# A change to a kernel

A Trainium2 kernel in raw Bass. Each change is traced through the code before it is run; then its result is given, and at the end why.

## The inputs

From the reference program:

~~~python
D_MODEL = 1024
BATCH = 1
SEQ = 256
DEPTH = 1
CONV_CH = 512
CONV_WIDTH = 31
N_HEADS = 8
HEAD_DIM = 64
ATTN_W = N_HEADS * HEAD_DIM
MOBA_BLOCK = 256
MOBA_TOPK = 3
Q_CHUNK = 128
N_EXPERTS = 32
TOP_K = 4
D_FF = D_MODEL
SWIGLU_LIMIT = 7.0
SWIGLU_ALPHA = 1.702
MOE_ROWS = 256
N_IN = 2 * CONV_CH + 3 * ATTN_W + 2 * D_MODEL
EPS = 1e-6
kernel_name = "hybrid_conformer_moba_moe_block"
_drawn_inputs = setup_inputs
def setup_inputs(seed: int = 0) -> dict:
    key = jax.random.key(seed)
    ks = jax.random.split(key, 20)
    L, D, C, A, E, F = DEPTH, D_MODEL, CONV_CH, ATTN_W, N_EXPERTS, D_FF
    n = jax.random.normal
    f32 = jnp.float32
    return {
        "x": n(ks[0], (BATCH, SEQ, D), f32),
        "norm1_g": 1.0 + 0.01 * n(ks[1], (L, D), f32),
        "w_in": n(ks[2], (L, D, N_IN), f32) * D ** -0.5,
        "b_gates": 0.01 * n(ks[3], (L, 2 * D), f32),
        "conv_dw": n(ks[4], (L, CONV_WIDTH, C), f32) * CONV_WIDTH ** -0.5,
        "conv_dw_b": 0.01 * n(ks[5], (L, C), f32),
        "conv_ln_g": 1.0 + 0.01 * n(ks[6], (L, C), f32),
        "conv_ln_b": 0.01 * n(ks[7], (L, C), f32),
        "w_conv_out": n(ks[8], (L, C, D), f32) * C ** -0.5,
        "q_norm_g": 1.0 + 0.01 * n(ks[9], (L, HEAD_DIM), f32),
        "k_norm_g": 1.0 + 0.01 * n(ks[10], (L, HEAD_DIM), f32),
        "w_attn_out": n(ks[11], (L, A, D), f32) * A ** -0.5,
        "w_out": n(ks[12], (L, D, D), f32) * D ** -0.5,
        "norm2_g": 1.0 + 0.01 * n(ks[13], (L, D), f32),
        "w_router": n(ks[14], (L, D, E), f32) * D ** -0.5,
        "b_router": 0.01 * n(ks[15], (L, E), f32),
        "w_up_gate": n(ks[16], (L, E, D, 2 * F), f32) * D ** -0.5,
        "b_up_gate": 0.01 * n(ks[17], (L, E, 2 * F), f32),
        "w_down": n(ks[18], (L, E, F, D), f32) * F ** -0.5,
        "b_down": 0.01 * n(ks[19], (L, E, D), f32),
    }
def setup_inputs(seed=0):
    import zlib
    import numpy as np
    out = dict(_drawn_inputs(seed))
    spreads = {}
    factors = {'norm1_g': 2.987,
     'b_gates': 8.0,
     'conv_dw_b': 8.72,
     'conv_ln_g': 68.217,
     'conv_ln_b': 76.35,
     'q_norm_g': 22.674,
     'k_norm_g': 8.0,
     'b_router': 10.332,
     'b_up_gate': 25.768,
     'b_down': 95.153,
     'norm2_g': 12.052}
    for name, (base, spread) in spreads.items():
        noise = np.random.default_rng([zlib.crc32(name.encode()), seed]).standard_normal(out[name].shape)
        drawn = base * np.exp(spread * noise) if base else spread * noise
        out[name] = __import__('jax').numpy.asarray(drawn.astype(out[name].dtype))
    for name, factor in factors.items():
        out[name] = (out[name] * factor).astype(out[name].dtype)
    return out
~~~

## The kernel

This version passes the check below. Parts that the changes do not touch are left out, as marked.

~~~python
import concourse.bass as bass
from concourse import mybir
from contextlib import ExitStack
F32 = mybir.dt.float32
F32R = mybir.dt.float32r
I32 = mybir.dt.int32
U32 = mybir.dt.uint32
ALU = mybir.AluOpType
ACT = mybir.ActivationFunctionType
AX = mybir.AxisListType
P = 128
T = 256
MT = T // P
D = 1024
KD = D // P
# ... lines 16 to 21 left out
E = 32
TOPK = 4
# ... lines 24 to 27 left out
SLOTS = 32
# ... lines 29 to 31 left out
ITEMS = TOPK * T // SLOTS + E
T_FIRST, T_EXPERT, T_TILE, T_ORDER = 0, E + 1, E + 1 + ITEMS, E + 1 + 2 * ITEMS
T_LEAD = T_ORDER + E
TABLE = T_LEAD + 1
# ... lines 36 to 38 left out
DOWNS = 1
# ... lines 40 to 43 left out
def hybrid_block(nc, x, norm1_g, w_in, b_gates, conv_dw, conv_dw_b, conv_ln_g, conv_ln_b, w_conv_out,
# ... lines 45 to 47 left out
    with ctx:
# ... lines 49 to 64 left out
        REG_M = sb("reg_m", [P, 1280])
        REG_R = sb("reg_r", [P, 1152])
# ... lines 67 to 104 left out
        rows = REG_R[0:30, 512:640]
# ... lines 106 to 109 left out
        past = REG_R[0:E, 1024:1024 + ITEMS]
        ACT_A, ACT_B, ACT_C = [REG_M[:, 256 * i:256 * i + 256] for i in range(3)]
        actT = REG_R[:, 896:1152].rearrange("p (r s) -> p r s", r=KD)
        XT = REG_R[:, 0:KD * SLOTS].rearrange("p (k s) -> p k s", k=KD)
# ... lines 114 to 118 left out
        wr = REG_M[:, 0:KD * E].rearrange("p (k e) -> p k e", k=KD)
        ident = sb("ident", [P, P])
        tri = REG_M[:, 768:768 + P]
        ones = REG_M[:, 896:896 + P]
        iota = sb("iota", [P, T + 1])
        par = sb("par", [P, 30])
        g1c = sb("g1c", [P, KD])
        g2c = sb("g2c", [P, KD])
        dwT = REG_M[:, 256:256 + KC * TAPS].rearrange("p (c w) -> p c w", c=KC)
        epst = sb("epst", [P, 1])
        st = sb("st", [P, 24])
# ... lines 130 to 139 left out
        ev = REG_M[:, 380:380 + MT * E].rearrange("p (m e) -> p m e", m=MT)
        parts = REG_R[:, 0:MT * P].rearrange("p (m t) -> p m t", m=MT)
        top = REG_M[:, 633:633 + 16 * MT].rearrange("p (m a j) -> p m a j", m=MT, a=2)
        gt4 = REG_M[:, 444:444 + MT * TOPK].rearrange("p (m j) -> p m j", m=MT)
        gate = sb("gate", [P, MT, E])
        msk = REG_M[:, 452:452 + MT * E].rearrange("p (m e) -> p m e", m=MT)
        pos = sb("pos", [P, MT, E])
        steps_over = REG_M[0:E, 548:548 + MAX_TILES]
        wide = REG_M[0:E, 556:556 + 1]
        key = REG_M[0:E, 557:557 + 4]
        turn = REG_M[0:E, 561:561 + 1]
        before = REG_M[0:E, 562:562 + E]
        at_turn = REG_M[0:E, 594:594 + E + 1]
        exp_col = REG_M[0:E, 630:630 + 3]
        by_turn = REG_M[0:E, 627:627 + 2]
        later = REG_M[0:E, 629:629 + 1]
        cum = sb("cum", [1, TABLE], I32)
        pick = sb("pick", [P, E])
# ... lines 158 to 160 left out
        bup = sb("bup", [P, 512])
        sel = sb("sel", [P, P])
        ys = sb("ys", [P, 2, 512], F32R)
        u2T = nc.alloc_sbuf_tensor_at("u2t", [P, KD * P], F32, offset=nc.sbuf_base - 4 * KD * P)[:, :].rearrange("p (k t) -> p k t", k=KD)
        hotT = sb("hotT", [P, MT, P], F32R)
        bgc = par[:, 0:16]
        dwb, lng, lnb = par[:, 16:20], par[:, 20:24], par[:, 24:28]
        qg, kg = par[:, 28:29], par[:, 29:30]
        bank = [ctx.enter_context(nc.psum_tensor(f"bank{i}", [P, 512], F32)) for i in range(8)]
        UP, ROWS, GA, YB = bank[0:4]
        GT = ROWS[2 * E:4 * E, T:2 * T]
        def up_columns(a, k, q):
            return up[a][:, k, :].rearrange("p (g f) -> p g f", g=2)[:, :, 256 * q:256 * q + 256]
# ... lines 174 to 180 stand in the diff
            return [sem(n) for n in names.split()]
        g0_rest = sem("g0_rest")
        par_in, g1_in, small_in, bup_in, bdown_in, out_sem = sems("par_in g1_in small_in bup_in bdown_in out_sem")
        x_in = [sem(f"x_in{m}") for m in range(MT)]
        half_in = [[sem(f"half_in{s}_{b}") for b in range(2)] for s in range(2)]
        first_half_used = sem("first_half_used")
# ... lines 187 to 192 left out
        pool_const, expert_const = sems("pool_const expert_const")
        act_step, dve_step, pool_step = sems("act_step dve_step pool_step")
        bank_full = [sem(f"bank_full{i}") for i in range(4)]
        bank_free = [sem(f"bank_free{i}") for i in range(4)]
        ssx, rstd_ready, rstd_row, u_ready, par_full, par_ready = sems("ssx rstd_ready rstd_row u_ready par_full par_ready")
        w_hi_ready, w_lo_ready, u_hi_ready, u_lo_ready = sems("w_hi_ready w_lo_ready u_hi_ready u_lo_ready")
        mix_hi, mix_lo, cv_hi, cv_lo, o_hi = sems("mix_hi mix_lo cv_hi cv_lo o_hi")
        q_copied, qk_std, rqk_ready, qk_scaled, qkT_full, qkT_ready = sems("q_copied qk_std rqk_ready qk_scaled qkT_full qkT_ready")
        s_full, nmx_ready, exp_done, rsm_ready = sems("s_full nmx_ready exp_done rsm_ready")
        p_scaled, t_full, t_read, pv_done, o_read = sems("p_scaled t_full t_read pv_done o_read")
# ... lines 203 to 209 stand in the diff
        hot_built, rest_built, sel_ready, gathered, rows_turned = sems("hot_built rest_built sel_ready gathered rows_turned")
        xt_ready, scattered_left, scattered, hotT_full, hotT_ready = sems("xt_ready scattered_left scattered hotT_full hotT_ready")
        up_done = [sem(f"up_done{c}") for c in range(UPS)]
        down_left = sem("down_left")
        down_done = [sem(f"down_done{c}") for c in range(DOWNS)]
        clip_ready, lin_ready, sigm_ready, act_ready, actT_ready = sems("clip_ready lin_ready sigm_ready act_ready actT_ready")
        y_high, y_ready, moe_step = sems("y_high y_ready moe_step")
        out_first, out_second = sems("out_first out_second")
# ... lines 218 to 245 left out
        def group_use(i, b):
            return U_G + 2 * i + b
        U_ATT = U_G + 2 * GROUPS
        U_CONV = U_ATT + 4
        U_OUT = U_CONV + 4
        U_U2T = U_OUT + 4
# ... lines 252 to 260 stand in the diff
        LAST_USE = [group_use(i, 1) for i in range(GROUPS)] + [U_ATT + 3, U_CONV + 3, U_OUT + 1, U_OUT + 3]
        def full(eng, u):
            eng.wait_ge(bank_full[u % 4], u // 4 + 1)
        def freed(eng, u):
            eng.wait_ge(bank_free[u % 4], u // 4 + 1)
        def used(eng, i):
            full(eng, LAST_USE[i])
# ... lines 268 to 279 left out
        def _(sp):
# ... lines 281 to 290 left out
            def load_up_rows(a, first, end, e):
                n = 2 * FF
                sp.dma_start((UP_EVEN, UP_ODD)[a][:, n * first:n * end],
                             w_up_gate[e, :, :].rearrange("(p k) n -> p (k n)", k=KD)[:, n * first:n * end]
                             ).then_inc(up_in[a][first // UPK], 16)
            def load_down(a, first, end, e):
                n = 2 * D
                sp.dma_start((DOWN_EVEN, DOWN_ODD)[a][:, n * first:n * end],
                             w_down[e, :, :].rearrange("(p r) n -> p (r n)", r=KD)[:, n * first:n * end]
                             ).then_inc(down_in[a][0], 16)
# ... lines 301 to 304 left out
            def load_parameters():
                sp.dma_start(dwr, conv_dw).then_inc(par_in, 16)
                sp.dma_start(rows[0:16, :], b_gates.rearrange("(r c) -> r c", c=P)).then_inc(par_in, 16)
                for r, src in ((28, q_norm_g), (29, k_norm_g)):
                    sp.dma_start(rows[r:r + 1, :].rearrange("r (h d) -> r h d", h=2),
                                 src.rearrange("(r h d) -> r h d", r=1, h=1).to_broadcast([1, 2, HD])).then_inc(par_in, 16)
                for r, src in ((16, conv_dw_b), (20, conv_ln_g), (24, conv_ln_b)):
                    sp.dma_start(rows[r:r + 4, :], src.rearrange("(r c) -> r c", c=P)).then_inc(par_in, 16)
                sp.dma_start(g2c[:], norm2_g.rearrange("(p k) -> p k", k=KD)).then_inc(par_in, 16)
                sp.dma_start(brt[:], b_router.partition_broadcast(P)).then_inc(small_in, 16)
                sp.dma_start(wr[:], w_router.rearrange("(p k) n -> p k n", k=KD)).then_inc(small_in, 16)
            first = w_whole(0)[2]
            for c in range(4):
                sp.dma_start(first[:, 2 * c:2 * c + 2, 0:256], win[:, 2 * c:2 * c + 2, 0:256]).then_inc(g0_in[c], 16)
            sp.dma_start(first[:, :, 256:512], win[:, :, 256:512]).then_inc(g0_rest, 16)
# ... lines 320 to 326 left out
            for i in range(3, CONV_W):
# ... lines 328 to 331 left out
                if i == 5:
                    for q in range(4):
                        sp.dma_start(bup[q * E:(q + 1) * E, :].rearrange("e (g f) -> e g f", g=2),
                                     b_up_gate.rearrange("e (g h f) -> e g h f", g=2, h=4)[:, :, q, :]).then_inc(bup_in, 16)
# ... lines 336 to 363 left out
            load_down(0, 3, 4, 0)
            def expert_of(t):
                return sp.value_load(cum[0:1, bass.ds(t + T_ORDER, 1)], min_val=0, max_val=E - 1)
            def items_before(t):
                return sp.value_load(cum[0:1, bass.ds(t + T_FIRST, 1)], min_val=1, max_val=ITEMS - 1)
            def fetch_up(a, e, items):
                n = UPK * 2 * FF
                for c in range(UPS):
# ... lines 372 to 384 stand in the diff
                for c in range(DOWNS):
                    sp.wait_ge(down_done[c], items)
                    sp.dma_start(down_part(a, c, n), w_down[bass.ds(e, 1), :, :].rearrange("e (p r) n -> p (e r n)", r=KD)[:, n * c:n * c + n]
                                 ).then_inc(down_in[a][c], 16)
            def fetch_last_up(a, e, items):
                n = 2 * FF
                src = w_up_gate[bass.ds(e, 1), :, :].rearrange("e (p k) n -> p (e k n)", k=KD)
                sp.wait_ge(up_done[0], items)
                sp.dma_start(up_part(a, 0, UPK * n), src[:, 0:UPK * n]).then_inc(up_in[a][0], 16)
                sp.wait_ge(up_done[1], items)
                for c in range(UPK):
                    sp.dma_start(up_part(a, UPK + c, n), src[:, n * (UPK + c):n * (UPK + c + 1)]).then_inc(last_up[c], 16)
            def fetch_last_down(a, e, items):
                n = 2 * D
                sp.wait_ge(down_done[DOWNS - 1], items)
# ... lines 400 to 404 left out
                            for t in (down_part(a, 3, n), src[:, 3 * n:4 * n])]
                    sp.dma_start(pair[0], pair[1]).then_inc(last_in[3 + half], 16)
            def fetch(t, a, down, up=fetch_up):
                items = items_before(t - 1)
                e = expert_of(t)
                up(a, e, items)
# ... lines 411 to 420 stand in the diff
                for a in range(2):
                    fetch(sp.snap(2 * pair + a), a, fetch_down)
            fetch(E - 2, 0, fetch_down)
            fetch(E - 1, 1, fetch_last_down, fetch_last_up)
            for half in range(2):
                sp.wait_ge(out_second, half + 1)
# ... lines 427 to 429 left out
        def _(pool):
            nc.gpsimd.memset(ones[:], 1.0).then_inc(pool_step, 1)
# ... lines 432 to 444 left out
            nc.gpsimd.affine_select(out=dist[:, 0:P], in_=dist[:, 0:P], compare_op=ALU.is_ge, fill=FAR,
                                    base=0, pattern=[[-1, P]], channel_multiplier=1).then_inc(pool_const, 1)
            nc.gpsimd.affine_select(out=dist[:, P:3 * P], in_=dist[:, P:3 * P], compare_op=ALU.is_ge, fill=FAR,
                                    base=P, pattern=[[-1, T]], channel_multiplier=1).then_inc(pool_const, 1)
            nc.gpsimd.memset(hp, 0.0).then_inc(pool_const, 1)
            for h in range(HEADS):
                nc.gpsimd.memset(steep[:].rearrange("p (m h) -> p m h", m=MT)[:, :, h:h + 1], -2.0 ** (8.0 * (h + 1) / HEADS)).then_inc(slopes_set, 1)
            nc.gpsimd.iota(exp_col[:, 1:2], [[0, 1]], base=0, channel_multiplier=1,
                           allow_small_or_imprecise_dtypes=True).then_inc(expert_const, 1)
# ... lines 454 to 460 stand in the diff
            for q in range(4):
                pool.wait_ge(pool_const, 6 + 2 * q)
                nc.gpsimd.tensor_copy(pick[q * E:(q + 1) * E, :], ident[0:E, 0:E]).then_inc(pool_const, 1)
# ... lines 464 to 469 stand in the diff
            def step(ins):
                steps[0] += 1
                ins.then_inc(act_step, 1)
                act.wait_ge(act_step, steps[0])
            act.dma_start(g1c[:], norm1_g.rearrange("(p k) -> p k", k=KD)).then_inc(g1_in, 16)
            act.wait_ge(pool_const, 1)
            step(nc.scalar.activation(st[:, 2:3], epst[:], ACT.Sqrt))
            for m in range(MT):
                act.wait_ge(x_in[m], 16)
                step(nc.scalar.activation(x_squares, hx[:, m, :], ACT.Square, accum_out=st[:, m:m + 1]))
            nc.scalar.activation(st[:, 2:4], st[:, 0:2], ACT.Sqrt, bias=epst[:], scale=1.0 / D).then_inc(ssx, 1)
            def weights_high(i, b):
# ... lines 482 to 488 left out
                nc.scalar.activation(hi, w, ACT.Identity).then_inc(w_hi_ready, 1)
            weights_high(0, 1)
            for half in range(2):
                act.wait_ge(u_ready, half + 1)
                ks = slice(4 * half, 4 * half + 4)
                nc.scalar.activation(u_r[0][half], uT[:, ks, :], ACT.Identity).then_inc(u_hi_ready, 1)
# ... lines 495 to 497 left out
            nc.scalar.activation(aT[:, 2:4, :], bank[(U_G + 1) % 4][:].rearrange("p (a b) -> p a b", a=2),
                                 ACT.Identity).then_inc(bank_free[(U_G + 1) % 4], 1)
            for b in range(2):
                weights_high(2, b)
            for b in range(2):
                u = U_G + 2 + b
                full(act, u)
                nc.scalar.activation(sq[:, 2 * b:2 * b + 2, :], bank[u % 4][:].rearrange("p (a b) -> p a b", a=2),
                                     ACT.Sigmoid).then_inc(bank_free[u % 4], 1)
            for b in range(2):
                weights_high(3, b)
            for i, t in enumerate((qn, kn)):
                for m in range(MT):
                    u = U_G + 4 + 2 * i + m
                    full(act, u)
                    nc.scalar.activation(t[:, m, :], bank[u % 4][:], ACT.Identity).then_inc(q_copied, 1)
# ... lines 514 to 518 left out
                    ins.then_inc(bank_free[u % 4], 1)
                    freed(act, u)
                    weights_high(4 + i, m)
            nc.scalar.activation(rqk[:], ssqk[:], ACT.Sqrt, bias=epst[:], scale=1.0 / HD).then_inc(qk_std, 1)
            for m in range(MT):
                u = U_G + 8 + m
                full(act, u)
                nc.scalar.activation(vv[:, m, :], bank[u % 4][:], ACT.Identity).then_inc(bank_free[u % 4], 1)
# ... lines 527 to 534 left out
            for i in range(16):
# ... lines 536 to 551 left out
                if 0 <= h < HEADS:
                    act.wait_ge(rsm_ready, h + 1)
                    s = sc[h % 3]
                    nc.scalar.activation(s[:, 0:P], s[:, 0:P], ACT.Identity, scale=rsm[:, h % 2, 0:1]).then_inc(p_scaled, 1)
                    nc.scalar.activation(s[:, P:3 * P], s[:, P:3 * P], ACT.Identity, scale=rsm[:, h % 2, 1:2]).then_inc(p_scaled, 1)
                h = i - EXPS - 2
                if 0 <= h < HEADS:
# ... lines 559 to 561 left out
                    nc.scalar.activation(pT[h % 2], T_BANK[:, 0:384].rearrange("p (a b) -> p a b", a=3),
                                         ACT.Identity).then_inc(t_read, 1)
                c, odd = divmod(i - EXPS - 4, 2)
                if 0 <= c < KC and not odd:
                    act.wait_ge(pv_done, 2 * c + 2)
                    nc.scalar.activation(ao_r[0][:, c, :], O_BANK[:, 0:T], ACT.Identity).then_inc(o_hi, 1)
# ... lines 568 to 582 left out
            nc.scalar.activation(st[:, 8:10], VAR_BANK[:, 0:MT], ACT.Sqrt, bias=epst[:], scale=1.0 / CC).then_inc(conv_std, 1)
            for c in range(KC):
                if c % 2 == 0:
                    act.wait_ge(norm_ready, c // 2 + 1)
                nc.scalar.activation(cv[:, c, :], xc[:, c, :], ACT.Silu, bias=lnb[:, c:c + 1], scale=lng[:, c:c + 1]).then_inc(cT_ready, 1)
            for b in range(2):
                act.wait_ge(cT_ready, 2 * b + 2)
                nc.scalar.activation(cv_r[0][:, 2 * b:2 * b + 2, :], cv[:, 2 * b:2 * b + 2, :], ACT.Identity).then_inc(cv_hi, 1)
# ... lines 591 to 594 left out
            for b in range(4):
# ... lines 596 to 598 left out
                if b == 2:
                    full(act, U_CONV + 3)
                nc.scalar.activation(u_r[0][b // 2][:, 2 * (b % 2):2 * (b % 2) + 2, :], mixT[:, 2 * b:2 * b + 2, :], ACT.Identity).then_inc(mix_hi, 1)
            for b in range(2):
                weights_high(OUT_W + 1, b)
            step(nc.scalar.activation(st[:, 14:15], epst[:], ACT.Sqrt))
            for m in range(MT):
                freed(act, U_OUT + m)
                step(nc.scalar.activation(junk2[:, 0:512], hx[:, m, 0:512], ACT.Square, accum_out=st[:, 22 + m:23 + m]))
            step(nc.scalar.activation(st[:, 20:22], st[:, 22:24], ACT.Identity, bias=epst[:], scale=1.0 / D))
            for m in range(MT):
# ... lines 610 to 615 stand in the diff
                nc.scalar.activation(gt4[:, m, :], top[:, m, 0, 0:TOPK], ACT.Exp, bias=st[:, 16 + m:17 + m],
                                     accum_out=st[:, 18 + m:19 + m]).then_inc(expg, 1)
            for m in range(MT):
                nc.scalar.activation(ev[:, m, :], lg[:, m, 0:E], ACT.Exp, bias=st[:, 16 + m:17 + m]).then_inc(expg, 1)
            act.wait_ge(gt_full, 1)
            nc.scalar.activation(gT[:], GT, ACT.Identity).then_inc(gt_copied, 1)
            act.wait_ge(cum_ready, 1)
            for half in range(2):
                act.dma_start(bdown[half * E:(half + 1) * E, :], b_down[:, 512 * half:512 * half + 512]).then_inc(bdown_in, 16)
            items = act.value_load(cum[0:1, E:E + 1], min_val=1, max_val=ITEMS - 1)
            with act.Fori(0, items) as n:
# ... lines 627 to 630 left out
                for half, done in enumerate((down_left, down_done[DOWNS - 1])):
                    act.wait_ge(done, n + 1)
                    r = slice(half * 64, half * 64 + 64)
                    nc.scalar.activation(ys[0:64, half, :], YB[r, :], ACT.Identity, scale=gslot[r, :]).then_inc(y_high, 1)
            for half, done in enumerate((scattered_left, scattered)):
                act.wait_ge(done, items + 1)
                nc.scalar.activation(outs[:, 0, 512 * half:512 * half + 512], acc[half][:], ACT.Identity).then_inc(out_first, 1)
# ... lines 638 to 640 left out
        def _(dve):
# ... lines 642 to 646 left out
            def step(ins):
                dve.wait_ge(dve_step, done(ins))
            nc.vector.memset(hotT[:].bitcast(F32), 0.0).then_inc(hotT_ready, 1)
            dve.wait_ge(g1_in, 16)
            for b in range(4):
# ... lines 652 to 655 left out
                ins.then_inc(bank_free[u % 4], 1)
                if b == 0:
                    dve.wait_ge(ssx, 1)
                    nc.vector.reciprocal(st[:, 4:6], st[:, 2:4]).then_inc(rstd_ready, 1)
# ... lines 660 to 662 left out
            for half in range(2):
                ks = slice(4 * half, 4 * half + 4)
                nc.vector.tensor_tensor(uT[:, ks, :], xg[:, ks, :], RSTD_BANK[:, 0:T].unsqueeze(1).to_broadcast([P, 4, T]),
                                        ALU.mult).then_inc(u_ready, 1)
# ... lines 667 to 808 left out
            def mix_add(b):
# ... lines 810 to 813 left out
                nc.vector.tensor_tensor(prod, bank[u % 4][:].rearrange("p (a b) -> p a b", a=2),
                                        gates[:, 2 * b:2 * b + 2, :], ALU.mult).then_inc(bank_free[u % 4], 1)
                freed(dve, u)
                freed(dve, U_ATT + b)
                nc.vector.tensor_tensor(mixT[:, 2 * b:2 * b + 2, :], mixT[:, 2 * b:2 * b + 2, :], prod, ALU.add).then_inc(mix_ready, 1)
# ... lines 819 to 834 left out
            def add_to_h(n, m):
# ... lines 836 to 838 left out
                nc.vector.tensor_tensor(hs, hs, bank[u % 4][:], ALU.add).then_inc(bank_free[u % 4], 1)
            def build_hot(slot, e):
                for m in range(MT):
                    nc.vector.tensor_scalar(hot[:, m, :], slot, pos[:, m, e], st[:, 6 + m:7 + m], ALU.is_equal, ALU.mult).then_inc(hot_built, 1)
            def build_rest(slot, e):
                for m in range(MT):
                    nc.vector.tensor_scalar(hotg[:, m, :].rearrange("p (r s) -> p r s", r=REP),
                                            slot.unsqueeze(1).to_broadcast([P, REP, SLOTS]),
                                            pos[:, m, e], None, ALU.is_equal).then_inc(rest_built, 1)
                    nc.vector.tensor_scalar(gcur[:, m:m + 1], gate[:, m, e], 1.0, None, ALU.mult).then_inc(rest_built, 1)
            def build_sel(e):
                nc.vector.tensor_scalar(sel[:], quarter_of[:], pick[:, e], None, ALU.mult).then_inc(sel_ready, 1)
# ... lines 851 to 853 left out
            build_sel(slice(0, 1))
            for m in range(MT):
                add_to_h(0, m)
            def copy_parts(m):
                dve.wait_ge(parts_full, m + 1)
                nc.vector.tensor_copy(parts[:, m, :], PARTS[m][:, 0:P]).then_inc(parts_copied, 1)
            for m in range(MT):
                add_to_h(1, m)
# ... lines 862 to 893 stand in the diff
            slot_starts = iota[0:E, 0:T].rearrange("e (k s) -> e k s", s=SLOTS)[:, 1:MAX_TILES, 0]
# ... lines 895 to 905 stand in the diff
            step(nc.vector.tensor_scalar(key[:, 1:2], w, float(WIDE_EVERY), WIDE_FIRST + 0.5, ALU.mult, ALU.add))
# ... lines 907 to 937 stand in the diff
            done(nc.vector.tensor_copy(cum[0:1, T_EXPERT:T_EXPERT + ITEMS], ib[0:1, 64:64 + ITEMS]))
            step(nc.vector.tensor_tensor(trow, iota[0:1, 0:ITEMS], ib[0:1, 128:128 + ITEMS], ALU.subtract))
            nc.vector.tensor_scalar(cum[0:1, T_TILE:T_TILE + ITEMS], trow, MAX_TILES - 1.0, None, ALU.min).then_inc(cum_ready, 1)
            nc.vector.memset(ys[:].bitcast(F32), 0.0).then_inc(y_ready, 2)
            def expert_of(n):
                return dve.value_load(cum[0:1, bass.ds(n + T_EXPERT, 1)], min_val=0, max_val=E - 1)
            def slot_of(n):
                j = dve.value_load(cum[0:1, bass.ds(n + T_TILE, 1)], min_val=0, max_val=MAX_TILES - 1)
                return iota[:, bass.ds(j * SLOTS + 1, SLOTS)]
            dve.wait_ge(gate_ready, MT)
            dve.wait_ge(cum_ready, 1)
            items = dve.value_load(cum[0:1, E:E + 1], min_val=1, max_val=ITEMS - 1)
            with dve.Fori(0, items) as n:
# ... lines 951 to 956 left out
                nc.vector.tensor_scalar(ACT_A, UP[:, 0:256], LIMIT, None, ALU.min).then_inc(clip_ready, 1)
                nc.vector.tensor_scalar(ACT_C, UP[:, 256:512], LIMIT, -LIMIT, ALU.min, ALU.max).then_inc(lin_ready, 1)
                dve.wait_ge(lin_ready, n + 1)
                dve.wait_ge(clip_ready, n + 1)
                nc.vector.scalar_tensor_tensor(ACT_C, ACT_C, 1.0, ACT_A, ALU.add, ALU.mult).then_inc(moe_step, 1)
                dve.wait_ge(moe_step, 2 * n + 1)
                dve.wait_ge(sigm_ready, n + 1)
                nc.vector.tensor_tensor(ACT_A, ACT_C, ACT_B, ALU.mult).then_inc(act_ready, 1)
# ... lines 965 to 967 left out
                nc.vector.tensor_copy(hotT[:], GA[:, 0:T].rearrange("p (m t) -> p m t", m=MT)).then_inc(moe_step, 1)
                nc.vector.tensor_copy(gslot[:], GA[:, T:T + 1]).then_inc(hotT_ready, 1)
# ... lines 970 to 972 left out
                for half in range(2):
                    r = slice(half * 64, half * 64 + 64)
                    dve.wait_ge(y_high, 2 * n + half + 1)
                    nc.vector.scalar_tensor_tensor(ys[64:P, half, :], YB[r, :], gslot[0:64, :], ys[0:64, half, :].bitcast(F32),
                                                   ALU.mult, ALU.subtract).then_inc(y_ready, 1)
            for half, done in enumerate((scattered_left, scattered)):
                dve.wait_ge(done, items + 1)
                nc.vector.tensor_copy(outs[:, 1, 512 * half:512 * half + 512], acc[2 + half][:]).then_inc(out_second, 1)
        @block.tensor
        def _(pe):
            mm = nc.tensor.matmul
            def claim(u):
                if u >= 4:
                    freed(pe, u - 4)
# ... lines 987 to 1171 left out
            def branch(i, base, src, b, before=None, after=None):
# ... lines 1173 to 1177 left out
                for c in range(2):
# ... lines 1179 to 1181 left out
                    if c == 1:
                        ins.then_inc(bank_full[u % 4], 1)
                    elif after:
                        after()
            def conv_mean():
                pe.wait_ge(nmx_ready, 2 * HEADS)
                pe.wait_ge(csum_ready, 1)
                mm(MEAN_BANK[:, 0:T], ones[:], csum, start=True, stop=True).then_inc(mean_full, 1)
# ... lines 1190 to 1213 left out
            def transpose_h(m):
                freed(pe, U_OUT + m)
                freed(pe, U_OUT + 2 + m)
                for b in range(2):
# ... lines 1218 to 1222 left out
                    ins.then_inc(bank_full[u % 4], 1)
            def logit_parts(m, b):
                freed(pe, U_U2T + 2 * m + b)
                for q in range(4):
                    k = 4 * b + q
                    ins = mm(PARTS[m][q * E:(q + 1) * E, 0:P], wr[:, k, :], u2T[:, k, :],
                             start=(b == 0), stop=(b == 1), skip_group_check=True)
                return ins
            def clear(j):
                mm(acc[j][:, 0:T], hotT[:, 0, :], hotT[:].rearrange("p m t -> p (m t)"), start=True, stop=False, skip_group_check=True)
            split(OUT_W + 1, 0)
            out_product(OUT_W + 1, 0, 0, 4)
            out_product(OUT_W + 1, 1, 0, 4).then_inc(out_half, 1)
            split(OUT_W + 1, 1)
            out_product(OUT_W + 1, 0, 4, 8)
# ... lines 1238 to 1244 stand in the diff
            pe.wait_ge(pool_const, 14)
# ... lines 1246 to 1259 stand in the diff
                        ins = mm(o[q * SLOTS:(q + 1) * SLOTS, 0:256], hot[:, m, :], hx[:, m, 256 * q:256 * q + 256],
                                 start=(m == 0), stop=(m == MT - 1))
                ins.then_inc(gathered, 1)
            pe.wait_ge(tab_ready, 1)
            claim(U_TAB)
# ... lines 1265 to 1314 stand in the diff
                    for m in range(MT):
                        ins = mm(acc[2 * m + half][:], hotT[:, m, :], ys[:, half, :], start=False, stop=False, skip_group_check=True)
                    ins.then_inc(done, 1)
            def up_landed(a, c, pair, first):
                if a == 1:
                    return 16 * pair + 48
                if first:
                    return 64 if c == 0 else 48
                return 16 * pair + (96 if c == 0 else 64)
            def tile(n, a, pair, first=False, last=False):
# ... lines 1325 to 1328 left out
                pe.wait_ge(xt_ready, n + 1)
                for k in range(KD):
                    if last and k >= UPK:
                        pe.wait_ge(last_up[k - UPK], 16)
                    elif k % UPK == 0:
                        pe.wait_ge(up_in[a][k // UPK], up_landed(a, k // UPK, pair, first))
                    for q in range(REP):
                        ins = mm(UP[q * SLOTS:(q + 1) * SLOTS, :], XT[:, k, :], up_columns(a, k, q),
                                 start=False, stop=(k == KD - 1), skip_group_check=True)
                    if k % UPK == UPK - 1:
# ... lines 1339 to 1344 stand in the diff
                for m in range(MT):
                    nc.tensor.transpose(GA[:, m * P:(m + 1) * P], hotg[:, m, :], ident[:])
                mm(GA[:, T:T + 1], hotg[:, 0, :], gcur[:, 0:1], start=True, stop=False)
                mm(GA[:, T:T + 1], hotg[:, 1, :], gcur[:, 1:2], start=False, stop=True).then_inc(hotT_full, 1)
                pe.wait_ge(hot_built, MT * n + 2 * MT)
                if first:
                    pe.wait_ge(gt_copied, 1)
                gather(ROWS)
# ... lines 1353 to 1370 left out
                ins.then_inc(down_done[DOWNS - 1], 1)
            def tiles_of(e, a, pair, last=False):
                first = pe.value_load(cum[0:1, bass.ds(e, 1)], min_val=0, max_val=ITEMS - 1)
                end = pe.value_load(cum[0:1, bass.ds(e + 1, 1)], min_val=1, max_val=ITEMS - 1)
                with pe.Fori(first, end) as n:
                    tile(n, a, pair, last=last)
            end = pe.alloc_register("first_end")
# ... lines 1378 to 1394 left out
            items = pe.value_load(cum[0:1, E:E + 1], min_val=1, max_val=ITEMS - 1)
            pe.wait_ge(hotT_ready, items + 1)
# ... lines 1397 to 1415 left out
~~~

## The check

Each version is built for the chip and then run in the instruction-level simulator with its race detector on. The run must end, and the outputs must be finite and agree with the reference within bounds. A version can fail by a data race, a semaphore race, a deadlock, NaN or inf, wrong values, a read of memory that it has not written, or a refusal by the build. The simulator fills memory that was never written with NaN and refuses most reads of bytes that still belong to an earlier tile.

## Change 1, to the kernel above

~~~diff
--- before.py
+++ after.py
@@ -174,7 +174,7 @@
         S_BANKS, T_BANK, O_BANK = bank[4:6], bank[6], bank[7]
         PAR_BANK, RSTD_BANK = bank[4:6]
         PARTS = bank[6:8]
-        COUNTS = UP[0:E, 2 * E:2 * E + 1]
+        COUNTS = YB[0:E, 2 * E:2 * E + 1]
         MEAN_BANK, VAR_BANK = bank[4:6]
         acc = bank[4:8]
         def sems(names):
@@ -203,7 +203,7 @@
         a_ready, cv_done, csum_ready, norm_ready, cT_ready = sems("a_ready cv_done csum_ready norm_ready cT_ready")
         slopes_set, mean_full, var_full, conv_std, conv_rstd, rstd_full = sems("slopes_set mean_full var_full conv_std conv_rstd rstd_full")
         gates_ready, mix_ready, out_half = sems("gates_ready mix_ready out_half")
-        std2, rstd2, v0_ready, expg, tab_ready = sems("std2 rstd2 v0_ready expg tab_ready")
+        wr_ready, std2, rstd2, v0_ready, expg, tab_ready = sems("wr_ready std2 rstd2 v0_ready expg tab_ready")
         parts_full, parts_copied, logits_second, counts_full, counts_read = sems("parts_full parts_copied logits_second counts_full counts_read")
         gate_ready, wide_ready, cum_ready = sems("gate_ready wide_ready cum_ready")
         gt_full, gt_copied, turn_copied, lead_ready, order_ready = sems("gt_full gt_copied turn_copied lead_ready order_ready")
@@ -252,9 +252,9 @@
         U_LOG = U_U2T + 4
         U_TAB = U_LOG + 1
         U_WIDE = U_TAB + 2
-        U_KEYS = U_TAB + 4
+        U_KEYS = U_TAB + 3
         U_TURN = U_TAB + 6
-        U_ENDS = U_TAB + 8
+        U_ENDS = U_TAB + 7
         U_ITEMS = U_TAB + 10
         SCORES = 2
         EXPS = SCORES + 1
@@ -372,13 +372,13 @@
                     sp.wait_ge(up_done[c], items)
                     sp.dma_start(up_part(a, c, n), w_up_gate[bass.ds(e, 1), :, :].rearrange("e (p k) n -> p (e k n)", k=KD)[:, n * c:n * c + n]
                                  ).then_inc(up_in[a][c], 16)
-            def fetch_up_sooner(a, e, items):
+            def fetch_third_up(a, items):
                 n = 2 * FF
                 for first, end, c, done in ((0, 1, 0, up_row[0]), (1, 2, 0, up_row[1]), (2, 4, 0, up_done[0]),
                                             (4, 6, 1, up_done[1]), (6, 8, 1, up_done[1])):
                     sp.wait_ge(done, items)
                     sp.dma_start((UP_EVEN, UP_ODD)[a][:, n * first:n * end],
-                                 w_up_gate[bass.ds(e, 1), :, :].rearrange("e (p k) n -> p (e k n)", k=KD)[:, n * first:n * end]
+                                 w_up_gate[2, :, :].rearrange("(p k) n -> p (k n)", k=KD)[:, n * first:n * end]
                                  ).then_inc(up_in[a][c], 16)
             def fetch_down(a, e, items):
                 n = DOWNK * D
@@ -411,10 +411,9 @@
                 down(a, e, items)
             sp.wait_ge(lead_ready, 1)
             lead = sp.value_load(cum[0:1, T_LEAD:T_LEAD + 1], min_val=1, max_val=ITEMS - 1)
-            sp.wait_ge(order_ready, 1)
-            third = expert_of(2)
-            fetch_up_sooner(0, third, lead)
-            fetch_down(0, third, lead)
+            fetch_third_up(0, lead)
+            sp.wait_ge(down_done[0], lead)
+            load_down(0, 0, 4, 2)
             sp.wait_ge(cum_ready, 1)
             fetch(3, 1, fetch_down)
             with sp.Fori(2, E // 2 - 1) as pair:
@@ -454,7 +453,7 @@
             nc.gpsimd.iota(exp_col[:, 2:3], [[0, 1]], base=0, channel_multiplier=-1,
                            allow_small_or_imprecise_dtypes=True).then_inc(expert_const, 1)
             pool.wait_ge(expert_const, 2)
-            nc.gpsimd.tensor_scalar(later[:], exp_col[:, 1:2], 2.0, None, ALU.is_ge).then_inc(expert_const, 1)
+            nc.gpsimd.tensor_scalar(later[:], exp_col[:, 1:2], 4.0, None, ALU.is_ge).then_inc(expert_const, 1)
             nc.gpsimd.memset(steps_over[:], 1.0).then_inc(expert_const, 1)
             nc.gpsimd.memset(quarter_of[:], 0.0).then_inc(pool_step, 1)
             pool.wait_ge(pool_step, 5)
@@ -464,6 +463,9 @@
                 pool.wait_ge(pool_const, 7 + 2 * q)
                 nc.gpsimd.memset(quarter_of[q * E:(q + 1) * E, q * SLOTS:(q + 1) * SLOTS], 1.0).then_inc(pool_const, 1)
             pool.wait_ge(pool_const, 14)
+            pool.wait_ge(par_in, 16 * 8)
+            pool.wait_ge(small_in, 32)
+            nc.gpsimd.tensor_tensor(wr, wr, g2c[:].unsqueeze(2).to_broadcast([P, KD, E]), ALU.mult).then_inc(wr_ready, 1)
         @block.scalar
         def _(act):
             steps = [0]
@@ -610,6 +612,10 @@
                 freed(act, U_OUT + 2 + m)
                 step(nc.scalar.activation(junk2[:, 512:1024], hx[:, m, 512:1024], ACT.Square, accum_out=st[:, 12 + m:13 + m]))
                 nc.scalar.activation(st[:, 14 + m:15 + m], st[:, 12 + m:13 + m], ACT.Sqrt, bias=st[:, 20 + m:21 + m], scale=1.0 / D).then_inc(std2, 1)
+            full(act, U_U2T + 3)
+            act.wait_ge(parts_full, 1)
+            nc.scalar.activation(u2T[:, 4:8, :], bank[(U_U2T + 3) % 4][:].rearrange("p (a b) -> p a b", a=4),
+                                 ACT.Identity).then_inc(bank_free[(U_U2T + 3) % 4], 1)
             nc.scalar.activation(mx[:, 0, 0:1], epst[:], ACT.Exp)
             act.wait_ge(v0_ready, 1)
             for m in range(MT):
@@ -862,32 +868,39 @@
                 if m == 1:
                     dve.wait_ge(std2, 1)
                     copy_parts(0)
-                for b in range(2):
+                for b in range(2 - m):
                     u = U_U2T + 2 * m + b
                     full(dve, u)
-                    nc.vector.tensor_tensor(u2T[:, 4 * b:4 * b + 4, :],
-                                            bank[u % 4][:].rearrange("p (a b) -> p a b", a=4),
-                                            g2c[:, 4 * b:4 * b + 4].unsqueeze(2).to_broadcast([P, 4, P]),
-                                            ALU.mult).then_inc(bank_free[u % 4], 1)
+                    nc.vector.tensor_copy(u2T[:, 4 * b:4 * b + 4, :], bank[u % 4][:].rearrange("p (a b) -> p a b", a=4)).then_inc(bank_free[u % 4], 1)
             dve.wait_ge(std2, MT)
             nc.vector.reciprocal(st[:, 6:8], st[:, 14:16]).then_inc(rstd2, 1)
             dve.wait_ge(rstd2, 1)
             dve.wait_ge(small_in, 32)
             def biased(m, logits):
                 return nc.vector.scalar_tensor_tensor(lg[:, m, 0:E], logits, st[:, 6 + m:7 + m], brt[:], ALU.mult, ALU.add)
-            def choose(m):
+            def largest(m):
                 step(nc.vector.max(top[:, m, 0, :], lg[:, m, 0:E]))
                 step(nc.vector.match_replace(kept[:, m, :], top[:, m, :, 0:4], lg[:, m, :], LARGEST))
+            def choose(m):
                 nc.vector.tensor_tensor(msk[:, m, :], kept[:, m, 0:E], lg[:, m, 0:E], ALU.not_equal).then_inc(tab_ready, 1)
             full(dve, U_LOG)
             biased(0, bank[U_LOG % 4][:, 0:E]).then_inc(bank_free[U_LOG % 4], 1)
+            freed(dve, U_LOG)
+            largest(0)
             copy_parts(1)
-            freed(dve, U_LOG)
             choose(0)
             dve.wait_ge(logits_second, 1)
-            step(biased(1, UP[:, 0:E]))
+            step(biased(1, bank[U_LOG % 4][:, E:2 * E]))
+            largest(1)
             choose(1)
             nc.vector.tensor_scalar(st[:, 16:18], top[:, :, 0, 0], -1.0, None, ALU.mult).then_inc(v0_ready, 1)
+            full(dve, U_TAB)
+            tb = bank[U_TAB % 4]
+            dve.wait_ge(tab_ready, MT)
+            nc.vector.scalar_tensor_tensor(pos[:], tb[:, 0:2 * E].rearrange("p (m e) -> p m e", m=MT), 1.0, msk[:],
+                                           ALU.add, ALU.mult).then_inc(bank_free[U_TAB % 4], 1)
+            freed(dve, U_TAB)
+            build_hot(iota[:, 1:1 + SLOTS], slice(0, 1))
             dve.wait_ge(counts_full, 1)
             dve.wait_ge(expert_const, 4)
             nc.vector.tensor_scalar(wide[:], COUNTS, float(WIDE), later[:], ALU.is_gt, ALU.mult).then_inc(wide_ready, 1)
@@ -895,11 +908,19 @@
             nc.vector.tensor_scalar(steps_over[:, 1:MAX_TILES], slot_starts, COUNTS, None, ALU.is_lt).then_inc(counts_read, 1)
             dve.wait_ge(counts_read, 1)
             step(nc.vector.tensor_reduce(exp_col[:, 0:1], steps_over[:], AX.X, ALU.add))
-            full(dve, U_TAB)
-            tb = bank[U_TAB % 4]
-            dve.wait_ge(tab_ready, MT)
-            nc.vector.scalar_tensor_tensor(pos[:], tb[:, 0:2 * E].rearrange("p (m e) -> p m e", m=MT), 1.0, msk[:],
-                                           ALU.add, ALU.mult).then_inc(bank_free[U_TAB % 4], 1)
+            nc.vector.tensor_copy(cum[0:1, T_LEAD:T_LEAD + 1], exp_col[0:1, 0:1]).then_inc(lead_ready, 1)
+            dve.wait_ge(expg, 2 * MT)
+            step(nc.vector.reciprocal(st[:, 18:20], st[:, 18:20]))
+            for m in range(MT):
+                nc.vector.scalar_tensor_tensor(gate[:, m, :], ev[:, m, :], st[:, 18 + m:19 + m], msk[:, m, :], ALU.mult, ALU.mult).then_inc(gate_ready, 1)
+            def rows_turn(n, rows):
+                dve.wait_ge(gathered, n + 1)
+                nc.vector.transpose(XT, rows[:, 0:256].rearrange("p (f k) -> p k f", k=KD)).then_inc(rows_turned, 1)
+            def rows_scale(n):
+                dve.wait_ge(rows_turned, n + 1)
+                nc.vector.tensor_tensor(XT, XT, g2c[:].unsqueeze(2).to_broadcast([P, KD, SLOTS]), ALU.mult).then_inc(xt_ready, 1)
+            rows_turn(0, GA)
+            rows_scale(0)
             full(dve, U_WIDE)
             w = bank[U_WIDE % 4][0:E, 0:1]
             step(nc.vector.scalar_tensor_tensor(key[:, 0:1], exp_col[:, 1:2], -2.0, w, ALU.add, ALU.subtract))
@@ -907,31 +928,16 @@
             dve.wait_ge(wide_ready, 1)
             step(nc.vector.tensor_scalar(key[:, 2:3], key[:, 1:2], key[:, 0:1], wide[:], ALU.subtract, ALU.mult))
             nc.vector.tensor_tensor(key[:, 3:4], key[:, 2:3], key[:, 0:1], ALU.add).then_inc(bank_free[U_WIDE % 4], 1)
-            freed(dve, U_TAB)
-            build_hot(iota[:, 1:1 + SLOTS], slice(0, 1))
-            dve.wait_ge(expg, 2 * MT)
-            step(nc.vector.reciprocal(st[:, 18:20], st[:, 18:20]))
-            for m in range(MT):
-                nc.vector.scalar_tensor_tensor(gate[:, m, :], ev[:, m, :], st[:, 18 + m:19 + m], msk[:, m, :], ALU.mult, ALU.mult).then_inc(gate_ready, 1)
             freed(dve, U_WIDE)
-            def rows_turn(n, rows):
-                dve.wait_ge(gathered, n + 1)
-                nc.vector.transpose(XT, rows[:, 0:256].rearrange("p (f k) -> p k f", k=KD)).then_inc(rows_turned, 1)
-            def rows_scale(n):
-                dve.wait_ge(rows_turned, n + 1)
-                nc.vector.tensor_tensor(XT, XT, g2c[:].unsqueeze(2).to_broadcast([P, KD, SLOTS]), ALU.mult).then_inc(xt_ready, 1)
             full(dve, U_KEYS)
             step(nc.vector.tensor_scalar(before[:], bank[U_KEYS % 4][0:E, 0:E], key[:, 3:4], None, ALU.is_lt))
             step(nc.vector.tensor_reduce(turn[:], before[:], AX.X, ALU.add))
             nc.vector.tensor_scalar(at_turn[:], iota[0:E, 0:E + 1], turn[:], None, ALU.is_equal).then_inc(bank_free[U_KEYS % 4], 1)
-            rows_turn(0, GA)
             full(dve, U_TURN)
             nc.vector.tensor_copy(by_turn[:], bank[U_TURN % 4][0:E, 0:2]).then_inc(turn_copied, 1)
             nc.vector.tensor_copy(cum[0:1, T_ORDER:T_ORDER + E], bank[U_TURN % 4][0:1, 64:64 + E]).then_inc(order_ready, 1)
             full(dve, U_ENDS)
             nc.vector.tensor_scalar(past, iota[0:E, 0:ITEMS], bank[U_ENDS % 4][0:E, 0:1], None, ALU.is_ge).then_inc(bank_free[U_ENDS % 4], 1)
-            rows_scale(0)
-            nc.vector.tensor_copy(cum[0:1, T_LEAD:T_LEAD + 1], exp_col[0:1, 0:1]).then_inc(lead_ready, 1)
             full(dve, U_ITEMS)
             ib = bank[U_ITEMS % 4]
             done(nc.vector.tensor_copy(cum[0:1, T_FIRST:T_FIRST + E + 1], ib[0:1, 0:E + 1]))
@@ -1238,7 +1244,7 @@
             out_product(OUT_W + 1, 1, 4, 6)
             transpose_h(0)
             out_product(OUT_W + 1, 1, 6, 8)
-            pe.wait_ge(small_in, 32)
+            pe.wait_ge(wr_ready, 1)
             logit_parts(0, 0)
             logit_parts(0, 1).then_inc(parts_full, 1)
             transpose_h(1)
@@ -1246,14 +1252,13 @@
             pe.wait_ge(parts_copied, 1)
             claim(U_LOG)
             mm(bank[U_LOG % 4][:, 0:E], parts[:, 0, :], pick[:], start=True, stop=True).then_inc(bank_full[U_LOG % 4], 1)
-            for j in range(2):
-                clear(j)
+            clear(0)
             logit_parts(1, 0)
             logit_parts(1, 1).then_inc(parts_full, 1)
+            clear(1)
             pe.wait_ge(parts_copied, 2)
-            mm(UP[:, 0:E], parts[:, 1, :], pick[:], start=True, stop=True).then_inc(logits_second, 1)
-            for j in range(2, 4):
-                clear(j)
+            mm(bank[U_LOG % 4][:, E:2 * E], parts[:, 1, :], pick[:], start=True, stop=True).then_inc(logits_second, 1)
+            clear(2)
             def gather(o):
                 for m in range(MT):
                     for q in range(REP):
@@ -1265,50 +1270,56 @@
             tb = bank[U_TAB % 4]
             mm(tb[:, 0:E], tri[:], msk[:, 0, :], start=True, stop=True)
             mm(tb[:, E:2 * E], ones[:], msk[:, 0, :], start=True, stop=False)
+            def bias(n):
+                pe.wait_ge(sel_ready, n + 1)
+                mm(UP[:], sel[:], bup[:], start=True, stop=False, skip_group_check=True)
+            freed(pe, U_U2T + 2)
+            pe.wait_ge(bup_in, 64)
+            bias(0)
             pe.wait_ge(tab_ready, MT)
+            mm(tb[:, E:2 * E], tri[:], msk[:, 1, :], start=False, stop=True).then_inc(bank_full[U_TAB % 4], 1)
             mm(COUNTS, msk[:, 0, :], ones[:, 0:1], start=True, stop=False)
             mm(COUNTS, msk[:, 1, :], ones[:, 0:1], start=False, stop=True).then_inc(counts_full, 1)
-            mm(tb[:, E:2 * E], tri[:], msk[:, 1, :], start=False, stop=True).then_inc(bank_full[U_TAB % 4], 1)
+            freed(pe, U_LOG)
+            pe.wait_ge(hot_built, MT)
+            gather(GA)
             pe.wait_ge(wide_ready, 1)
             claim(U_WIDE)
             mm(bank[U_WIDE % 4][0:E, 0:1], tri[0:E, 0:E], wide[:], start=True, stop=True).then_inc(bank_full[U_WIDE % 4], 1)
-            def bias(n):
-                pe.wait_ge(sel_ready, n + 1)
-                mm(UP[:], sel[:], bup[:], start=True, stop=False, skip_group_check=True)
-            pe.wait_ge(counts_read, 1)
-            pe.wait_ge(bup_in, 64)
-            bias(0)
-            freed(pe, U_WIDE)
-            claim(U_KEYS)
-            mm(bank[U_KEYS % 4][0:E, 0:E], key[:, 3:4].to_broadcast([E, E]), ident[0:E, 0:E], start=True, stop=True).then_inc(bank_full[U_KEYS % 4], 1)
-            freed(pe, U_LOG)
-            pe.wait_ge(hot_built, MT)
-            gather(GA)
-            freed(pe, U_KEYS)
-            claim(U_TURN)
-            o = bank[U_TURN % 4]
-            mm(o[0:E, 0:1], at_turn[:, 0:E], exp_col[:, 0:1], start=True, stop=True)
-            mm(o[0:E, 1:2], at_turn[:, 0:E], exp_col[:, 2:3], start=True, stop=False)
-            mm(o[0:E, 1:2], at_turn[:, 1:E + 1], exp_col[:, 1:2], start=False, stop=True)
-            mm(o[0:1, 64:64 + E], exp_col[:, 1:2], at_turn[:, 0:E], start=True, stop=True).then_inc(bank_full[U_TURN % 4], 1)
+            clear(3)
+            def rank_experts():
+                freed(pe, U_WIDE)
+                claim(U_KEYS)
+                mm(bank[U_KEYS % 4][0:E, 0:E], key[:, 3:4].to_broadcast([E, E]), ident[0:E, 0:E], start=True, stop=True).then_inc(bank_full[U_KEYS % 4], 1)
+            def order_experts():
+                freed(pe, U_KEYS)
+                o = bank[U_TURN % 4]
+                mm(o[0:E, 0:1], at_turn[:, 0:E], exp_col[:, 0:1], start=True, stop=True)
+                mm(o[0:E, 1:2], at_turn[:, 0:E], exp_col[:, 2:3], start=True, stop=False)
+                mm(o[0:E, 1:2], at_turn[:, 1:E + 1], exp_col[:, 1:2], start=False, stop=True)
+                mm(o[0:1, 64:64 + E], exp_col[:, 1:2], at_turn[:, 0:E], start=True, stop=True).then_inc(bank_full[U_TURN % 4], 1)
             def gates_turned(m):
                 for half in range(2):
                     ins = mm(GT[half * E:(half + 1) * E, m * P:(m + 1) * P], gate[:, m, :], ident[:], start=True, stop=True)
                 return ins
-            pe.wait_ge(gate_ready, MT)
-            gates_turned(0)
-            pe.wait_ge(turn_copied, 1)
-            claim(U_ENDS)
             tiles, jump = by_turn[:, 0:1], by_turn[:, 1:2]
-            mm(bank[U_ENDS % 4][0:E, 0:1], tri[0:E, 0:E], tiles, start=True, stop=False)
-            mm(bank[U_ENDS % 4][0:E, 0:1], ident[0:E, 0:E], tiles, start=False, stop=True).then_inc(bank_full[U_ENDS % 4], 1)
-            gates_turned(1).then_inc(gt_full, 1)
-            pe.wait_ge(order_ready, 1)
-            ib = bank[U_ITEMS % 4]
-            mm(ib[0:1, 0:E + 1], tiles, tri[0:E, 0:E + 1], start=True, stop=True)
-            freed(pe, U_ENDS)
-            mm(ib[0:1, 64:64 + ITEMS], jump, past, start=True, stop=True)
-            mm(ib[0:1, 128:128 + ITEMS], tiles, past, start=True, stop=True).then_inc(bank_full[U_ITEMS % 4], 1)
+            def add_tiles():
+                pe.wait_ge(turn_copied, 1)
+                claim(U_ENDS)
+                mm(bank[U_ENDS % 4][0:E, 0:1], tri[0:E, 0:E], tiles, start=True, stop=False)
+                mm(bank[U_ENDS % 4][0:E, 0:1], ident[0:E, 0:E], tiles, start=False, stop=True).then_inc(bank_full[U_ENDS % 4], 1)
+            def list_tiles():
+                pe.wait_ge(order_ready, 1)
+                ib = bank[U_ITEMS % 4]
+                mm(ib[0:1, 0:E + 1], tiles, tri[0:E, 0:E + 1], start=True, stop=True)
+                freed(pe, U_ENDS)
+                mm(ib[0:1, 64:64 + ITEMS], jump, past, start=True, stop=True)
+                mm(ib[0:1, 128:128 + ITEMS], tiles, past, start=True, stop=True).then_inc(bank_full[U_ITEMS % 4], 1)
+            def turn_gates():
+                pe.wait_ge(gate_ready, MT)
+                gates_turned(0)
+                gates_turned(1).then_inc(gt_full, 1)
+            table_steps = {0: rank_experts, 1: order_experts, 2: add_tiles, 3: list_tiles, 4: turn_gates}
             def scatter(n):
                 for half, done in enumerate((scattered_left, scattered)):
                     pe.wait_ge(y_ready, 2 * n + 1 + half)
@@ -1339,6 +1350,8 @@
                         ins.then_inc(up_done[k // UPK], 1)
                     elif first and k < 2:
                         ins.then_inc(up_row[k], 1)
+                    if first and k in table_steps:
+                        table_steps[k]()
                 pe.wait_ge(hotT_ready, n + 1)
                 scatter(n)
                 pe.wait_ge(rest_built, 2 * MT * n + 2 * MT)
~~~

### Trace

1. Hunks in order.
- COUNTS moves from UP (bank0) to YB (bank3), [0:32, 64:65].
- New semaphore wr_ready.
- U_KEYS becomes U_TAB+3, U_ENDS becomes U_TAB+7.
- SP fetches fixed expert 2 for turn 2 and drops `order_ready`.
- Pool: `later` threshold 2.0 to 4.0; `wr *= g2c` added.
- ACT takes the copy of bank (U_U2T+3)%4 into u2T[:, 4:8].
- DVE: u2T by plain copy; `largest` split off; second logits read from the U_LOG bank; pos, build_hot, gates and rows_turn(0) move earlier.
- PE: waits `wr_ready`; clear(0..3) spread out; bias(0), COUNTS and gather(GA) earlier; table matmuls move into `tile(first)` at k=0..4.

2. Banks. U_G is left out. Let r = U_TAB%4. The old code has `freed(pe, U_LOG)` before `gather(GA)`, and the new code has `freed(pe, U_U2T + 2)` before bias(0) writes UP. With U_U2T = U_TAB-5, U_U2T+2 is bank r+1 and U_LOG is bank r+3. Taking r+1 = 0 gives r = 3 and U_LOG = bank2 = GA, so both waits agree. The map is: U_U2T+0..3 in banks 2, 3, 0, 1; U_LOG bank2; U_TAB bank3; U_WIDE bank1; U_KEYS bank2 (was 3); U_TURN bank1; U_ENDS bank2 (was 3); U_ITEMS bank1.

3. Semaphore counts, with U_TAB = 4j+3.
- Bank2 uses: U_U2T 4j-2, U_LOG 4j+2, U_KEYS 4j+6, U_ENDS 4j+10. They are four apart, each with one bank_full increment and one bank_free increment from DVE, so `claim` and `freed` resolve.
- Bank1 uses: 4j+1, U_WIDE 4j+5, U_TURN 4j+9, U_ITEMS 4j+13. The old `claim(U_TURN)` equals `freed(U_WIDE)`, which `rank_experts` still waits for earlier on PE. ACT now supplies the bank_free increment for 4j+1 that DVE dropped with `range(2 - m)`. U_TURN has no free increment, and list_tiles waits on `order_ready` instead.

4. COUNTS now lies in bank3, and tb = bank[U_TAB % 4] is bank3 as well. Are the accumulation groups disturbed? The group on tb[:, E:2E] opens with start=True and closes with the `tri` matmul, which now stands before both COUNTS matmuls. bias(0) in between writes bank0. The COUNTS start clears bits only after that group is closed, and the data in columns 0:64 stays.

5. Same bank, two engines. PE issues:
`mm(tb[:, E:2 * E], tri[:], msk[:, 1, :], start=False, stop=True).then_inc(bank_full[U_TAB % 4], 1)`
`mm(COUNTS, msk[:, 0, :], ones[:, 0:1], start=True, stop=False)`
`mm(COUNTS, msk[:, 1, :], ...).then_inc(counts_full, 1)`
No wait stands between them. DVE does `full(dve, U_TAB)`, `dve.wait_ge(tab_ready, MT)`, then reads `tb[:, 0:2 * E]` on all 128 partitions for `pos`. Its `dve.wait_ge(counts_full, 1)` comes only after that read and after build_hot.
- Does a PE-side wait hold COUNTS back? This read's own increment is bank_free[3], and before COUNTS PE has neither `freed(pe, U_TAB)` nor a wait on a later DVE increment.
- Does a DVE-side wait cover it? bank_full[3] fires on the matmul before the COUNTS pair, so it says nothing about that pair.
So PE writes bank3, partitions 0:32, column 64, while DVE may read bank3, partitions 0:128, columns 0:64. The bytes are disjoint, but bank and quadrant 0 are shared. The Trainium skill, page "PSUM — Partial Sum Buffer", states that two engines on one bank × quadrant collide even at disjoint columns. Step 2's mapping rests on inference, so test it: if r were not 3, the new `freed(pe, U_U2T + 2)` would not guard UP and `freed(pe, U_LOG)` would not guard GA. The mapping holds, and the PE write and DVE read are unordered.

6. Second logits into bank2[:, E:2E]. DVE reads bank2[:, 0:E] in biased(0), then `freed(dve, U_LOG)`, largest(0), then copy_parts(1) increments parts_copied to 2. PE waits `parts_copied, 2` before the write, which closes the conflict. gather(GA) overwrites bank2 after `tab_ready, MT`, which follows `step(biased(1, ...))`.

7. ACT write of u2T[:, 4:8]. The earlier reader is logit_parts(0,1), covered by `act.wait_ge(parts_full, 1)`. The earlier DVE write is ordered through bank_free, then PE, then parts_full. The later reader logit_parts(1,1) waits `freed(pe, U_U2T + 3)`, which ACT increments. DVE's m=1, b=0 copy follows copy_parts(0) and its `parts_full` wait.

8. clear(j) against PARTS = bank6, bank7 = acc[2], acc[3]. clear(2) follows `parts_copied, 2`, and so does clear(3), so both DVE reads are finished. clear(0) and clear(1) touch banks 4 and 5 at nearly the old places.

9. Pool scaling of wr. par_in receives 1+1+2+3+1 = 8 printed DMAs, matching `16 * 8`; small_in receives 2, matching 32. Both are full counts. All operands are SBUF. The product g2·wr uses the same (p k) layout as the removed multiply. PE reads wr after `wr_ready`. wr is REG_M[:, 0:256]; any other users of those columns before the expert loop would sit in left-out lines.

10. Table steps in the first tile, bank2. rank_experts writes bank2 while it is also GA. DVE order is rows_turn(0, GA), rows_scale(0), then the key ops with bank_free[1]; tile waits `xt_ready`, so the transpose read has finished. add_tiles claims U_KEYS. The GA transposes later in tile follow list_tiles' `freed(pe, U_ENDS)`. The UP group in bank0 is untouched by these start=True matmuls in banks 1 and 2.

11. Bank1 and deadlock. order_experts follows `freed(U_WIDE)`. list_tiles waits `order_ready`, the second DVE read of U_TURN. turn_gates writes GT = ROWS[64:128, 256:512] right after U_ITEMS is signalled, while DVE reads ib[0:1]; these are quadrants 2 and 3 against quadrant 0, which that PSUM page allows. Each PE wait is met by DVE code that needs only earlier PE work. Whether the `first` tile runs once, and whether it needs cum_ready, is decided in left-out lines.

12. SP. `fetch_third_up` increments up_in[0][0] three times and up_in[0][1] twice, as before. `load_down(0, 0, 4, 2)` is one DMA with +16 on down_in[0][0], like fetch_down with DOWNS = 1. With `later` at 4.0, experts 0 to 3 are never wide and keep keys e-2-w, where w counts earlier wide experts and is 0 for them. Keys -2, -1, 0, 1 rank them first provided other keys are larger; WIDE_FIRST is left out. `lead` is copied after `step(tensor_reduce)`.

13. Weighing. Counts, operands and the moved table steps close on printed waits. The one open item is step 5: the COUNTS matmuls and DVE's `pos` read share bank3 quadrant 0 and are released by the same event with nothing ordering them on any schedule. The bytes do not overlap, so a pass remains possible if the detector judges by address, but the check lists bank conflicts as races. The forecast is a data race at the routing table, before any expert tile runs.

Verdict before the run: it fails with a data race (chance of passing: 30 in 100).

### Result

The version failed with a data race.

~~~text
PsumBankConflict: PSUM bank conflict (core 0): DVE READ(bank3) and the earlier PE WRITE(bank3) both use PSUM bank 3, partitions 0-31, and nothing orders them: the earlier instruction is PE instruction #1140 and engine DVE is only synchronized with PE instructions through #1138.
Prior Instruction I-2861 :  PE Matmult out=[dt.float32@bank3_set+64:[[512, 32], [1, 1]]] in=[dt.float32@reg_m_set+896:[[1280, 128], [1, 1]], dt.float32@reg_m_set+484:[[1280, 128], [1, 32]]] start_tensor_calc=False stop_tensor_calc=True tile_size=(128, 32) tile_position=(0, 0)  update:S[counts_full]++1
Current Instruction I-1357 : DVE TensorScalarPtr wait:S[tab_ready]>=2 out=[dt.float32@pos_set:[[64, 128], [1, 64]]] in=[dt.float32@bank3_set:[[512, 128], [1, 64]], 1, dt.float32@reg_m_set+452:[[1280, 128], [1, 64]]] op0=AluOpType.add reverse0=False op1=AluOpType.mult reverse1=False apply_transpose=False is_tensor_scalar_addr=False is_scalar_tensor_tensor=True is_tensor_tensor_scan=False negate_second_output=False  update:S[bank_free3]++1
~~~

## Trying a fix

Step 5 found it: PE #1140 is the second COUNTS matmul (column 64, `counts_full`); DVE's `pos` read, synchronized through #1138, has only `bank_full[3]`. Moving DVE's `counts_full` wait before that read covers both matmuls and keeps the closed `tb` group intact.

~~~diff
--- before.py
+++ after.py
@@ -898,9 +898,9 @@
             tb = bank[U_TAB % 4]
             dve.wait_ge(tab_ready, MT)
+            dve.wait_ge(counts_full, 1)
             nc.vector.scalar_tensor_tensor(pos[:], tb[:, 0:2 * E].rearrange("p (m e) -> p m e", m=MT), 1.0, msk[:],
                                            ALU.add, ALU.mult).then_inc(bank_free[U_TAB % 4], 1)
             freed(dve, U_TAB)
             build_hot(iota[:, 1:1 + SLOTS], slice(0, 1))
-            dve.wait_ge(counts_full, 1)
             dve.wait_ge(expert_const, 4)
             nc.vector.tensor_scalar(wide[:], COUNTS, float(WIDE), later[:], ALU.is_gt, ALU.mult).then_inc(wide_ready, 1)
~~~

The COUNTS pair needs only `tab_ready` and earlier PE work, so DVE's earlier wait cannot close a cycle. It orders #1139 and #1140 before the `pos` read, and no semaphore count changes. The next printed PE use of bank 3 comes after DVE has read COUNTS. The remaining risk is the table steps inside `tile(first)`: the lines that call it are left out, and the race may have hidden a deadlock or wrong table there. Chance of passing: 77 in 100.

The patched version passed the check.

The patched version passed, which confirms that the moved wait clears the reported conflict; it was not run on a chip. It cures the fault: the wait orders both COUNTS matmuls before the `pos` read. DVE gives up the overlap of `pos` with that pair. "The next printed PE use of bank 3" in the forecast is false: no later printed matmul writes bank3. Those into YB stand in left-out lines, so their order was guessed.

## Why change 1 failed

The rule is in the message and in the Trainium skill, "PSUM — Partial Sum Buffer": two engines may not use one bank × quadrant unordered, even at disjoint columns. In the old kernel COUNTS lay in UP (bank0), and the `tri` matmul with the `bank_full` increment came after the pair.

A run on a chip would also be at risk whenever the two overlap: that page reports `PSUM_COLLISION`, status 1004, and mostly wrong data for the reader.

The trace in hindsight. Step 5 decided it. Step 2 inferred U_TAB%4 = 3 from two waits because U_G is left out; the message's bank names confirm it. The doubt in step 13, "if the detector judges by address", is settled: it judges by bank and partitions.

Two sentences do not match the printed text. Step 1 lists COUNTS among the matmuls that moved earlier; the diff moves that pair later, behind `bias(0)` and the `tri` matmul, which is the move that step 5 turns on. Step 13 says that the check lists bank conflicts as races; its list names data races and no bank conflicts, and it is the result that shows a bank conflict reported as one. Step 10's "add_tiles claims U_KEYS" is loose: the call is `claim(U_ENDS)`, which waits for U_KEYS to be freed. Step 11's "needs only earlier PE work" leaves out ACT: DVE waits `expg, 2 * MT` before the gates, the turn of the rows and the keys. That closes no printed cycle, because the printed waits of ACT before those increments are met by work ahead of the first tile.

Step 9 (other users of wr's columns), step 11 (how often the `first` tile runs) and step 12 (WIDE_FIRST) rested on left-out lines. The patched version keeps the change's lines there and passed, so they brought no failure in the simulator for these inputs.

To carry over. When a small PSUM result is moved to another bank alias, or matmuls are reordered around a `bank_full` increment, resolve aliases and `% 4` indices to bank numbers. Then check that no matmul issued after the increment, unless a wait on either engine orders it against the released read, writes the bank × quadrant that the released engine reads, whatever the columns.
